# A change to a kernel

A Trainium2 kernel in Tile. Each change is traced through the code before it is run; then its result is given, and at the end why.

## The inputs

From the reference program:

~~~python
D_MODEL = 1024
BATCH = 1
SEQ = 512
DEPTH = 1
N_META = 16
BLOCK = 128
PAD_FRONT = BLOCK - N_META
N_HEADS = 8
QK_NOPE = 64
QK_ROPE = 32
V_DIM = 64
Q_LORA = 256
KV_LORA = 128
ROPE_THETA = 10000.0
ATTN_SCALE = (QK_NOPE + QK_ROPE) ** -0.5
ATTN_WIDTH = N_HEADS * V_DIM
CONV_DIM = 512
CONV_GROUPS = 8
CONV_W = 3
MIX_WIDTH = ATTN_WIDTH + CONV_DIM
IN_COLS = Q_LORA + KV_LORA + QK_ROPE + 3 * CONV_DIM
SPLITS = [Q_LORA, Q_LORA + KV_LORA, Q_LORA + KV_LORA + QK_ROPE,
          Q_LORA + KV_LORA + QK_ROPE + CONV_DIM, Q_LORA + KV_LORA + QK_ROPE + 2 * CONV_DIM]
N_GROUPS = 4
EXPERTS_PER_GROUP = 8
N_EXPERTS = N_GROUPS * EXPERTS_PER_GROUP
TOP_K = 2
D_FF = 256
EPS = 1e-6
NEG_INF = -1e30
kernel_name = "hymba_mla_shortconv_hier_moe"
_drawn_inputs = setup_inputs
def setup_inputs(seed: int = 0) -> dict:
    key = jax.random.key(seed)
    ks = jax.random.split(key, 32)
    f32 = jnp.float32
    def nrm(k, shape, fan_in):
        return jax.random.normal(k, shape, f32) * (fan_in ** -0.5)
    def gain(k, shape):
        return 1.0 + 0.05 * jax.random.normal(k, shape, f32)
    L = DEPTH
    return {
        "x": jax.random.normal(ks[0], (BATCH, SEQ, D_MODEL), f32),
        "positions": jnp.broadcast_to(jnp.arange(SEQ, dtype=jnp.int32), (BATCH, SEQ)),
        "meta_tokens": jax.random.normal(ks[1], (N_META, D_MODEL), f32),
        "pre_mix_norm": gain(ks[2], (L, D_MODEL)),
        "w_in": nrm(ks[3], (L, D_MODEL, IN_COLS), D_MODEL),
        "q_norm": gain(ks[4], (L, Q_LORA)),
        "w_uq": nrm(ks[5], (L, Q_LORA, N_HEADS * (QK_NOPE + QK_ROPE)), Q_LORA),
        "kv_norm": gain(ks[6], (L, KV_LORA)),
        "w_ukv": nrm(ks[7], (L, KV_LORA, N_HEADS * (QK_NOPE + V_DIM)), KV_LORA),
        "conv_w": nrm(ks[8], (L, CONV_W, CONV_DIM), CONV_W),
        "attn_out_norm": gain(ks[9], (L, ATTN_WIDTH)),
        "conv_out_norm": gain(ks[10], (L, CONV_DIM)),
        "w_out": nrm(ks[11], (L, MIX_WIDTH, D_MODEL), MIX_WIDTH),
        "post_mix_norm": gain(ks[12], (L, D_MODEL)),
        "pre_ffn_norm": gain(ks[13], (L, D_MODEL)),
        "w_group_router": nrm(ks[14], (L, D_MODEL, N_GROUPS), D_MODEL),
        "b_group_router": 0.01 * jax.random.normal(ks[15], (L, N_GROUPS), f32),
        "w_expert_router": nrm(ks[16], (L, D_MODEL, N_EXPERTS), D_MODEL),
        "b_expert_router": 0.01 * jax.random.normal(ks[17], (L, N_EXPERTS), f32),
        "w_gate": nrm(ks[18], (L, N_EXPERTS, D_MODEL, D_FF), D_MODEL),
        "w_up": nrm(ks[19], (L, N_EXPERTS, D_MODEL, D_FF), D_MODEL),
        "w_down": nrm(ks[20], (L, N_EXPERTS, D_FF, D_MODEL), D_FF),
        "w_sh_gate": nrm(ks[21], (L, D_MODEL, D_FF), D_MODEL),
        "w_sh_up": nrm(ks[22], (L, D_MODEL, D_FF), D_MODEL),
        "w_sh_down": nrm(ks[23], (L, D_FF, D_MODEL), D_FF),
        "post_ffn_norm": gain(ks[24], (L, D_MODEL)),
    }
def setup_inputs(seed=0):
    import zlib
    import numpy as np
    out = dict(_drawn_inputs(seed))
    spreads = {}
    factors = {'b_group_router': 82.935, 'b_expert_router': 3.627}
    for name, (base, spread) in spreads.items():
        noise = np.random.default_rng([zlib.crc32(name.encode()), seed]).standard_normal(out[name].shape)
        drawn = base * np.exp(spread * noise) if base else spread * noise
        out[name] = __import__('jax').numpy.asarray(drawn.astype(out[name].dtype))
    for name, factor in factors.items():
        out[name] = (out[name] * factor).astype(out[name].dtype)
    return out
~~~

## The kernel

This version passes the check below. Parts that the changes do not touch are left out, as marked.

~~~python
from contextlib import ExitStack
import concourse.bass as bass
import concourse.tile as tile
from concourse import mybir
from concourse.bass import ds
from concourse._compat import with_exitstack
F32 = mybir.dt.float32
F32R = mybir.dt.float32r
BF = mybir.dt.bfloat16
I32 = mybir.dt.int32
AF = mybir.ActivationFunctionType
OP = mybir.AluOpType
AX = mybir.AxisListType
ENG = mybir.EngineType
IOA = bass.IndirectOffsetOnAxis
P = 128
D = 1024
NT = 4
H = 8
SEQ = 512
NMETA = 16
EPS = 1e-6
SCALE = float((64 + 32) ** -0.5)
NE = 32
NP = NE // 2
CAP = 64
BIG = 65536
NEG = -1.0e30
NSLOT = 24
SW = 2056
OVF_AT = 5
HLPAIRS = ((0, 0), (0, 1), (1, 0))
INF = float("inf")
LOG = 0
NBANK = 8
TRACE = None
WARM = 20
AHEAD = 2
OUT_M = 8
K_WO = 1
CONV_FIRST = 12
GLAT = 9.0
OUT_EARLY = 1
LOOK = 3
PIECES = ((0, 512), (512, 768), (768, 1024))
P_ROUTER = 0
P_ROUTE = 1
G_POOL = 3
LAT = 0.13
LAT_FROM_PE = 0.28
LAT_TO_PE = 0.2
GROUPS = ((0, 3), (3, 4))
POOL_M = 4
class Progress:
    def __init__(self):
        self.t = dict.fromkeys(("PE", "DVE", "ACT", "POOL", "SP", "DMA"), 0.0)
        self.seen = {}
    @staticmethod
    def span(ap):
        if ap.space == bass.MemoryType.DRAM:
            return ap.name, 0, 1, 0, 1
        t = ap.tensor
        shape = list(t.shape)
        row = 1
        for q in shape[1:]:
            row *= q
        size = mybir.dt.size(ap.dtype)
        dims = list(ap.ap)
        p0, lo = divmod(int(ap.offset), row)
        hi = lo + 1 + sum(abs(s) * (n - 1) for s, n in dims[1:])
        return ap.name, lo * size, hi * size, p0, p0 + dims[0][1]
    def when(self, ap, write=False, eng="PE"):
        name, lo, hi, p0, p1 = self.span(ap)
        t = 0.0
        for a, b, q0, q1, end, w, e in self.seen.get(name, ()):
            if (w or write) and a < hi and lo < b and q0 < p1 and p0 < q1:
                if e != eng:
                    end += LAT_FROM_PE if e == "PE" else LAT_TO_PE if eng == "PE" else LAT
                elif e != "PE" and not write:
                    end += LAT
                t = max(t, end)
        return t
    def mark(self, ap, end, write, eng=None):
        name, lo, hi, p0, p1 = self.span(ap)
        old = self.seen.get(name, [])
        if write:
            old = [r for r in old if not (lo <= r[0] and r[1] <= hi and p0 <= r[2] and r[3] <= p1)]
        self.seen[name] = old[-60:] + [(lo, hi, p0, p1, end, write, eng)]
    def last(self, tile):
        return max([r[4] for r in self.seen.get(tile.name, ())], default=0.0)
    def cost(self, eng, op, outs, ins):
        n = max(q.free_size() for q in outs + ins)
        psum = any(q.space == bass.MemoryType.PSUM for q in outs + ins)
        if eng == "ACT":
            return 0.06 + n / 1200
        if eng == "POOL":
            return 0.13 + n * (0.0008 if op in ("memset", "iota") else 0.0023 if n > 16 else 0.18)
        if op == "reciprocal":
            return 0.06 + n * 0.006
        fast = op in ("tensor_copy", "tensor_scalar", "memset") and not psum
        return 0.065 + n / (1920 if fast else 960)
    def note(self, eng, op, a, k, cost=None):
        def ap(q):
            return hasattr(q, "tensor") and hasattr(q, "ap")
        k = dict(k)
        outs = [q for q in (k.pop("accum_out", None), k.pop("out", None)) if q is not None]
        a = list(a)
        if not any(True for q in outs if q is not None) or (a and ap(a[0]) and "out" not in k and len(outs) < 2 and op
                                                           not in ("indirect_dma_start",)):
            if a and ap(a[0]):
                outs.append(a.pop(0))
        ins = [q for q in list(a) + list(k.values()) if ap(q)]
# ... lines 113 to 117 left out
        by = "DMA" if "dma" in op else eng
# ... lines 119 to 134 left out
    def __init__(self, real, name, progress):
        self.real, self.name, self.progress = real, name, progress
    def __getattr__(self, op):
        f = getattr(self.real, op)
        def call(*a, **k):
            r = f(*a, **k)
            self.progress.note(self.name, op, a, k)
            return r
        return call
@with_exitstack
def hymba_kernel(ctx: ExitStack, tc: tile.TileContext, xT, xmT, x, meta, cpk, pos, wqkv, wconv, wuq, wukv,
                 wout, we, g_mix, g_ffn, g_post, wr, br, out):
    nc = tc.nc
    cp = ctx.enter_context(tc.tile_pool(name="cp", bufs=1))
    wk = ctx.enter_context(tc.tile_pool(name="wk", bufs=2))
    sl = ctx.enter_context(tc.tile_pool(name="sl", bufs=NSLOT))
    pp = ctx.enter_context(tc.tile_pool(name="pp", bufs=NBANK, space=bass.MemoryType.PSUM))
    dr = ctx.enter_context(tc.tile_pool(name="dr", bufs=1, space=bass.MemoryType.DRAM))
    ctx.enter_context(tc.manual_schedule())
    PR = Progress()
    V, S, G, Y = (Engine(e, n, PR) for e, n in ((nc.vector, "DVE"), (nc.scalar, "ACT"), (nc.gpsimd, "POOL"),
                                                (nc.sync, "SP")))
    T = nc.tensor
    class Slots:
        avail = [0.0] * NSLOT
        keep = NSLOT
        queue = []
        have = {}
    def log(what):
        if LOG:
            print(f"{PR.t['PE']:7.1f} {len(Slots.avail):3d} {Slots.keep:3d} {what} {len(Slots.have)}")
    def slot(name, dt=F32):
        assert Slots.avail, (name, list(Slots.have))
        t = sl.tile([P, SW], dt, name=name, tag="w")
        PR.mark(t, Slots.avail.pop(0), True)
        log("+ " + name)
        return t
    def pump():
        while Slots.queue and len(Slots.avail) > (Slots.keep if Slots.queue[0][3] is None else 1):
            if Slots.queue[0][3] and not Slots.queue[0][3]():
                break
            name, src, n, _ = Slots.queue.pop(0)
            t = slot(f"ld {name}")
            Y.dma_start(t[:, :n] if len(src.shape) == 2 else t[:, :n].rearrange("p (q d) -> p q d", q=2), src)
            Slots.have[name] = t
    def rel(*tiles):
        Slots.avail += [PR.last(t) for t in tiles]
        log(f"- {len(tiles)}")
        pump()
    def keep(n):
        Slots.keep = n
        pump()
    def got(name):
        if name not in Slots.have:
            raise RuntimeError(f"{name} is not loaded: free {len(Slots.avail)}, keep {Slots.keep}")
        return Slots.have.pop(name)
    banks = []
    held = []
    def done(t):
        if t in held:
            return INF
        r = PR.seen.get(t.name, ())
        w = max([q[4] for q in r if q[5]], default=0.0)
        e = max([q[4] for q in r if not q[5]], default=-1.0)
        return e if e >= w else INF
    def bank(name):
        t = pp.tile([P, 512], F32, name=name, tag="ps")
        if len(banks) >= NBANK:
            old = min(banks, key=done)
            assert done(old) < INF, (name, [b.name for b in banks])
            PR.mark(t, done(old), True)
            banks.remove(old)
        banks.append(t)
        return t
    def small(shape, name, dt=F32, bufs=1):
        return wk.tile(shape, dt, name=name, bufs=bufs)
    work = []
    def spawn(gen, prio):
        work.append([prio, len(work), None, gen])
        work.sort(key=lambda w: w[0])
    def run(until=None):
        while work and not (until and until()):
            now = PR.t["PE"]
            best, soon = None, INF
            pump()
            for w in work:
# ... lines 221 to 225 left out
            if best is None:
                raise RuntimeError(f"no work can go on: {[(w[0], w[3].__name__) for w in work]} {cv} {rt} "
                                   f"{len(Slots.avail)} {Slots.keep} {list(Slots.have)} {Slots.queue[:2]}")
            PR.t["PE"] = max(now, soon)
            try:
# ... lines 231 to 233 left out
    def at(*aps):
        return lambda: max(PR.when(a) for a in aps)
    def free_bank(n=1):
        def f():
            if len(banks) + n <= NBANK:
                return 0.0
            return sorted(done(b) for b in banks)[len(banks) + n - NBANK - 1]
        return f
    def room(n):
        return lambda: 0.0 if len(Slots.avail) >= n else INF
    def loaded(*names):
        return lambda: 0.0 if all(n in Slots.have for n in names) else INF
    def flag(d, *names):
        return lambda: 0.0 if all(n in d for n in names) else INF
    def idle(*eng):
        return lambda: max(PR.t[e] for e in eng) - 0.5
    def every(*needs):
        return lambda: max(f() for f in needs)
    def pe(f, cost, o, *ins, **kw):
        f(o, *ins, **kw)
        PR.note("PE", "mm", (o,) + ins, {}, cost)
    def mm(o, l, r, **kw):
        n = r.free_size()
        cost = max(4 * n / 2400, 0.19) if r.dtype == F32 else max(n / 2400, 0.107 if r.dtype == F32R else 0.055)
        pe(T.matmul, cost, o, l, r, **kw)
    def mm3(o, l, r, start=True, stop=True):
        for n, (a, b) in enumerate(HLPAIRS):
            mm(o, l[a], r[b], start=(start and n == 0), stop=(stop and n == 2))
    def cols(o, l, r, n, **kw):
        pe(T.matmul, max(4 * r.free_size() / 2400, 0.19) / n, o, l, r, **kw)
    def tr(o, i, idn=None):
        pe(T.transpose, 0.107, o, i, ident if idn is None else idn)
    def copy(o, i):
        n = o.free_size()
        if max(PR.t["ACT"], PR.t["PE"]) + 0.06 + n / 1200 <= max(PR.t["DVE"], PR.t["PE"]) + 0.065 + n / 960:
            S.activation(o, i, AF.Copy)
        else:
            V.tensor_copy(o, i)
    cv = {"m": 0}
    rt = {}
    t_d = dr.tile([SEQ, D], F32, name="t_d")
    h_d = dr.tile([SEQ, D], F32, name="h_d")
    XW = 514
    ck = cp.tile([P, cpk.shape[1]], F32, name="ck")
    G_PRE, G_Q, G_KV, G_AO, G_CO, C_W = 0, 8, 10, 11, 15, 19
    posi = cp.tile([P, NT], I32, name="posi")
    mt = slot("mt")
    xmr, xmg = (mt[:, D + i * P:D + (i + 1) * P].rearrange("p (k m) -> p k m", k=8) for i in range(2))
    m1 = slot("m1")
    vm, SMs = m1[:, 0:512], m1[:, 512:1024].rearrange("p (c h m) -> p c h m", c=NT, h=8)
    kmT = m1[:, 1024:1280].rearrange("p (h m) -> p h m", h=8)
    junk = m1.bitcast(BF)[:, 2 * 1280:2 * 1280 + D]
    xr = [slot(f"xr{i}") for i in range(2)]
    wq = [slot(f"wq{i}") for i in range(2)]
    for a, b in ((0, 1), (1, 2), (2, 4), (4, 6), (6, 8)):
        i, o = a // 4, a // 4 * 4
        Y.dma_start(wq[i][:, (a - o) * 416:(b - o) * 416], wqkv[:, a * 416:b * 416])
        if a == 0:
            S.dma_start(ck, cpk)
        Y.dma_start(xr[i][:, (a - o) * XW:(b - o) * XW], xT[:, a * XW:b * XW])
        if a == 2:
            Y.dma_start(xmr, xmT.rearrange("p (k m) -> p k m", k=8))
    xs = [slot(f"xs{i}") for i in range(2)]
    xh, xl = [slot(f"xh{i}", F32R) for i in range(2)], [slot(f"xl{i}", F32R) for i in range(2)]
    wqh, wql = [slot(f"wqh{i}", F32R) for i in range(2)], [slot(f"wql{i}", F32R) for i in range(2)]
    for q in range(2):
        Y.dma_start(xs[0][:, q * D:(q + 1) * D], x[q * P:(q + 1) * P, :])
    def queue_load(name, src, n=2048, ok=None):
        Slots.queue.append((name, src, n, ok))
    queue_load("conv0", wconv[0], ok=lambda: True)
    pump()
    Y.dma_start(mt[:NMETA, :D], meta)
    Y.dma_start(posi, pos)
    for q in range(2):
        Y.dma_start(xs[1][:, q * D:(q + 1) * D], x[(2 + q) * P:(3 + q) * P, :])
    queue_load("ukv", wukv, 1024, ok=lambda: True)
    queue_load("uq", wuq, ok=lambda: True)
    pump()
    for i in range(1, 6):
        queue_load(f"conv{i}", wconv[i], ok=lambda i=i: cv["m"] >= 2 * i - 4 and "go" in cv)
    for i in (2, 3, 0, 1):
        queue_load(f"out{i}", wout[:, i * 2048:(i + 1) * 2048],
                   ok=lambda i=i: cv["m"] >= OUT_M and ("att" in cv or i >= 2 and OUT_EARLY))
    pairs = [(j, j + NP) for j in range(NP)]
    for g in [(NE,)] + pairs:
        for i in range(3):
            if g == pairs[-1] and i == 2:
                queue_load("gp", g_post[None, :].to_broadcast([P, D]), D)
                for q in range(2):
                    queue_load(f"hb{q}", h_d[q * 256:(q + 1) * 256, :].rearrange("(q p) d -> p q d", p=P))
                for a, b in PIECES:
                    for e in g:
                        queue_load((e, 2, a), we[e, 2].rearrange("p (h f n) -> p h f n", h=2, f=2)[
                            :, a // 512, :, a % 512:a % 512 + b - a], 2 * (b - a))
                continue
            for e in g:
                queue_load((e, i), we[e, i])
    jp = small([P, P], "jp", I32)
    G.iota(jp, pattern=[[1, P]], base=0, channel_multiplier=-1)
    onesb = cp.tile([P, P], BF, name="onesb")
    V.memset(onesb, 1.0)
    ident = cp.tile([P, P], F32, name="ident")
    V.tensor_scalar(ident, jp, 0.0, None, op0=OP.is_equal)
    identb = cp.tile([P, P], BF, name="identb")
    V.tensor_copy(identb, ident)
    maskb = cp.tile([P, P], BF, name="maskb")
    V.tensor_scalar(maskb, jp, 0.0, NEG, op0=OP.is_gt, op1=OP.mult)
    upb = cp.tile([P, P], BF, name="upb")
    V.tensor_scalar(upb, jp, 0.0, None, op0=OP.is_gt)
    ones = cp.tile([P, 1], F32, name="ones")
    G.memset(ones, 1.0)
    neghalf = cp.tile([P, 16], F32, name="neghalf")
    G.memset(neghalf, -0.5)
    iot = cp.tile([P, SEQ], F32, name="iot")
    G.iota(iot, pattern=[[1, SEQ]], base=0, channel_multiplier=0, allow_small_or_imprecise_dtypes=True)
    iop = iot[:, 0:P]
    invf = cp.tile([P, 16], F32, name="invf")
    for i in range(16):
        G.memset(invf[:, i:i + 1], float(1.0 / (10000.0 ** (2 * i / 32.0))))
    G.memset(m1[:, 1024:1280], 0.0)
    sgn = cp.tile([P, NE], F32, name="sgn")
    G.memset(sgn[:, :NP], -1.0)
    G.memset(sgn[:, NP:], 1.0)
    desc = cp.tile([P, NE], F32, name="desc")
    G.iota(desc, pattern=[[-1, NE]], base=NE, channel_multiplier=0, allow_small_or_imprecise_dtypes=True)
    val = cp.tile([P, 2, NT, 2], F32, name="val")
    G.iota(val[:, :, :, 0], pattern=[[0, 2], [P, NT]], base=-BIG, channel_multiplier=1,
           allow_small_or_imprecise_dtypes=True)
    def rstd(o, ssq, invd):
        n = ssq.free_size()
        v = small([P, 16], "rst", bufs=4)
        V.tensor_scalar(v[:, :n], ssq, invd, EPS, op0=OP.mult, op1=OP.add)
        G.tensor_tensor(o, v[:, :n], neghalf[:, :n], op=OP.pow)
    def split_half(raw, q, name, g=None, lo=None):
        t = slot(name, F32R)
        src, hi = raw[:, q * 1024:(q + 1) * 1024], t.bitcast(F32)[:, :1024]
        if g is None:
            S.activation(t[:, :1024], src, AF.Copy)
            lo = lo or (V if PR.t["DVE"] + 1.2 < PR.t["POOL"] + 2.4 else G)
            lo.tensor_tensor(t[:, 1024:2048], src, hi, op=OP.subtract)
        else:
            S.activation(t[:, :1024], src, AF.Copy, scale=g)
            V.scalar_tensor_tensor(t[:, 1024:2048], src, g, hi, op0=OP.mult, op1=OP.subtract)
        return t
    kvs = slot("kvs", F32R)
    xmhl = kvs[:, 1280:1536].rearrange("p (a k m) -> p a k m", a=2, k=8)
    def xk(k, hl):
        return (xh, xl)[hl][k // 4][:, (k % 4) * XW:(k % 4 + 1) * XW]
    def wqk(k, hl):
        return (wqh, wql)[hl][k // 4][:, (k % 4) * 416:(k % 4 + 1) * 416]
# ... lines 384 to 387 left out
    for k in range(8):
        i, o = k // 4, (k % 4) * XW
        g = ck[:, G_PRE + k:G_PRE + k + 1]
        if k < 2 or k % 2 == 0:
            w0, w1 = (k % 4) * 416, (k % 4 + (1 if k < 2 else 2)) * 416
            S.activation(wqh[i][:, w0:w1], wq[i][:, w0:w1], AF.Copy)
# ... lines 394 to 397 left out
        for t in range(NT):
            mm3(pq[t][:, :416], [xk(k, a)[:, 2 + t * P:2 + (t + 1) * P] for a in range(2)],
                [wqk(k, a) for a in range(2)], k == 0, k == 7)
    V.tensor_tensor(xmg, xmr, ck[:, G_PRE:G_PRE + 8][:, :, None].to_broadcast([P, 8, NMETA]), op=OP.mult)
    V.tensor_copy(xmhl[:, 0], xmg)
    V.tensor_sub(xmhl[:, 1], xmg, xmhl.bitcast(F32)[:, 0])
# ... lines 404 to 406 left out
    ssc = cp.tile([P, NT], F32, name="ssc")
    rc = cp.tile([P, NT], F32, name="rc")
    conv_w, conv_raw = {}, {}
    def conv_split(m):
        if m % 2 == 0:
            conv_raw[m // 2] = got(f"conv{m // 2}")
        conv_w[m] = split_half(conv_raw[m // 2], m % 2, "cw", lo=None if m >= POOL_M else V)
        if m % 2 == 1:
            rel(conv_raw[m // 2])
    def conv_split_gen():
        for m in range(2, 12):
            yield lambda: (INF if m > cv["m"] + AHEAD or not Slots.avail or
                           (m % 2 == 0 and f"conv{m // 2}" not in Slots.have) else
                           max(PR.t["ACT"] - 0.5, PR.when(Slots.have[f"conv{m // 2}"]) if m % 2 == 0 else 0.0))
            conv_split(m)
    def conv_gen():
        cv["h"], cv["l"] = slot("cvh", F32R), slot("cvl", F32R)
        ctmp = slot("ctmp")
        gcS, y, gbS, cvt = ctmp[:, 0:514], ctmp[:, 514:1026], ctmp[:, 1026:1538], ctmp[:, 1538:2050]
        sqa = e2[:, 3 * XW:3 * XW + 512]
        for f in range(4):
            cw = [ck[:, C_W + 3 * f + q:C_W + 3 * f + q + 1] for q in range(3)]
            for kind in range(3):
                m = 3 * f + kind
                parts = ((0, 256), (256, 514)) if kind < 2 else ((2, 514),)
                yield every(flag(conv_w, m), free_bank(len(parts)))
                w = conv_w[m]
                yield at(w)
                ps = [bank("pc") for _ in parts]
                for k in range(8):
                    for q, (a, b) in enumerate(parts):
                        mm3(ps[q][:, :b - a], [w[:, o * 1024 + k * P:o * 1024 + (k + 1) * P] for o in range(2)],
                            [xk(k, o)[:, a:b] for o in range(2)], k == 0, k == 7)
                    yield
                rel(w)
                cv["m"] = m + 1
                for q, (a, b) in enumerate(parts):
                    if kind == 0:
                        V.tensor_tensor(gcS[:, a:b], ps[q][:, :b - a], R[:, 1, a:b], op=OP.mult)
                    elif kind == 1:
                        V.tensor_tensor(u[:, a:b], ps[q][:, :b - a], gcS[:, a:b], op=OP.mult)
                if kind == 1:
                    V.tensor_scalar(y, u[:, 0:512], cw[0], None, op0=OP.mult)
                    V.scalar_tensor_tensor(y, u[:, 1:513], cw[1], y, op0=OP.mult, op1=OP.add)
                    V.scalar_tensor_tensor(y, u[:, 2:514], cw[2], y, op0=OP.mult, op1=OP.add)
                elif kind == 2:
                    V.tensor_tensor(gbS, ps[0], R[:, 0, 2:514], op=OP.mult)
                    V.tensor_tensor(cvt, gbS, y, op=OP.mult)
                    o = slice(f * 512, (f + 1) * 512)
                    S.activation(cv["h"][:, o], cvt, AF.Copy)
                    V.tensor_tensor(cv["l"][:, o], cvt, cv["h"].bitcast(F32)[:, o], op=OP.subtract)
                    S.activation(gbS if f else sqa, cvt, AF.Square)
                    if f:
                        (V if f == 3 else G).tensor_tensor(sqa, sqa, gbS, op=OP.add)
        rel(*xh, *xl, ctmp)
        cv["cv"] = True
        yield every(at(sqa), free_bank())
        ps = bank("pss")
        for c in range(NT):
            mm(ps[:, c:c + 1], sqa[:, c * P:(c + 1) * P], ones, start=True, stop=True)
        V.tensor_copy(ssc, ps[:, :NT])
        rstd(rc, ssc, 1.0 / 512)
        rel(e2)
        cv["rc"] = True
    ssx = cp.tile([P, 16], F32, name="ssx")
# ... lines 472 to 477 left out
    r = cp.tile([P, 5], F32, name="r")
# ... lines 479 to 481 left out
    R = e2[:, 0:2 * XW].rearrange("p (a n) -> p a n", a=2)
# ... lines 483 to 495 left out
    def kh(h):
        return kT[h // 4][:, (h % 4) * 512:(h % 4 + 1) * 512]
    def qh(h):
        return qT[h // 4][:, (h % 4) * 512:(h % 4 + 1) * 512]
    def r_gen():
        yield at(r)
        tr(pqm[:, 256:256 + NMETA], r[:NMETA, 4:5].to_broadcast([NMETA, P]), ident[:NMETA, :NMETA])
        pr = bank("pr")
        for t in range(NT):
            tr(pr[:, t * P:(t + 1) * P], r[:, t:t + 1].to_broadcast([P, P]))
        V.tensor_copy(R[:, 0, 0:2], pqm[:, 270:272])
        V.tensor_copy(R[:, 0, 2:514], pr)
        V.tensor_tensor(R[:, 1], R[:, 0], R[:, 0], op=OP.mult)
        cv["R"] = True
    def krot_gen():
        for h in range(1, H):
            yield idle("POOL")
            G.tensor_copy(kh(h)[64:128], kh(0)[64:128])
        cv["krot"] = True
    def low_gen():
# ... lines 516 to 614 left out
        PI = 3.1415925
# ... lines 616 to 690 left out
    nmm = cp.tile([P, NT, 8], F32, name="nmm")
    steps = [(c, h) for c in range(NT) for h in range(H)]
    OUTP, stat, PTS, A = {}, {}, {}, {}
    sst = cp.tile([P, NT, 4], F32, name="sst")
    def pt(i):
        return A["p"][:, (i % LOOK) * 512:(i % LOOK) * 512 + (steps[i][0] + 1) * P]
    def qk(i):
# ... lines 698 to 702 left out
        if h == 0:
            stat[c] = (small([P, 8], "nm", bufs=2), small([P, 2, 8], "sm", bufs=2))
        nm, sm = stat[c]
        V.tensor_reduce(nm[:, h:h + 1], ps[:, :n], axis=AX.X, op=OP.max, negate=True)
        V.tensor_tensor(nm[:, h:h + 1], nm[:, h:h + 1], nmm[:, c, h:h + 1], op=OP.min)
        S.activation(pt(i), ps[:, :n], AF.Exp, bias=nm[:, h:h + 1], accum_out=sm[:, 0, h:h + 1])
        if h == H - 1:
            pm3 = SMs[:, c]
            V.tensor_tensor(pm3, pm3, nm[:, :, None].to_broadcast([P, 8, NMETA]), op=OP.add)
            S.activation(pm3, pm3, AF.Exp)
            V.tensor_reduce(sm[:, 1, :], pm3, axis=AX.X, op=OP.add)
            V.tensor_add(sm[:, 0, :], sm[:, 0, :], sm[:, 1, :])
            V.reciprocal(sm[:, 1, :], sm[:, 0, :])
            V.tensor_copy(A["ac"].rearrange("p (h d) -> p h d", h=8), sm[:, 1, :, None].to_broadcast([P, 8, 64]))
    def ptr(i):
        c, h = steps[i]
        n = (c + 1) * P
        ps = bank("pT")
        for b in range(c + 1):
            tr(ps[:, b * P:(b + 1) * P], pt(i)[:, b * P:(b + 1) * P])
        PTS[i] = A["t"][:, (i % 4) * 512:(i % 4) * 512 + n]
        copy(PTS[i], ps[:, :n])
    def pv(i):
        c, h = steps[i]
        if h == 0:
            OUTP[c] = bank("pO")
        for b in range(c + 1):
            for q in range(2):
                cols(OUTP[c][q * 64:(q + 1) * 64, (h // 2) * P:(h // 2 + 1) * P],
                     vt[0][:, b * 512 + (h + q) * 64:b * 512 + (h + q + 1) * 64], PTS[i + q][:, b * P:(b + 1) * P], 2,
                     start=(h == 0 and b == 0), stop=False, skip_group_check=True)
    def attn_gen():
        yield every(flag(cv, "meta", "krot"), room(4), lambda: 0.0 if cv["m"] >= CONV_FIRST else INF)
        A["a"], A["b"] = slot("att"), slot("att2")
        A["t"], A["p"] = A["a"], A["b"][:, 0:1536]
        A["ac"], A["m"] = A["b"][:, 1536:2048], m1[:, 1792:1792 + P]
        A["mg"] = [slot("mgh", F32R), slot("mgl", F32R)]
        for i in range(LOOK):
            yield free_bank()
            qk(i)
        for i, (c, h) in enumerate(steps):
            yield every(at(pt(i)), free_bank())
            ptr(i)
            if i + LOOK < len(steps):
                if steps[i + LOOK][1] == H - 1 and steps[i + LOOK][0]:
                    yield flag(cv, ("fin", steps[i + LOOK][0] - 1))
                yield free_bank()
                qk(i + LOOK)
            if h % 2 == 0 and i:
                yield every(at(PTS[i - 2], PTS[i - 1]), free_bank())
                pv(i - 2)
                if h == 0:
                    spawn(finish(c - 1), 1)
        yield at(PTS[i - 1], PTS[i])
        pv(i - 1)
        rel(*kT, *qT, *vt, A["a"])
        cv["att"] = True
        spawn(finish(NT - 1), 1)
    def finish(c):
        ac, pmT, mg = A["ac"], A["m"], A["mg"]
        yield every(at(ac), free_bank(2))
        pb = bank("prb")
        for i in range(4):
            tr(pb[:, i * P:(i + 1) * P], ac[:, i * P:(i + 1) * P])
        S.activation(ac, pb, AF.Copy)
        pb = bank("pmT")
        tr(pb[:, :P], SMs[:, c].rearrange("p h m -> p (h m)"))
        V.tensor_copy(pmT, pb[:, :P])
        yield at(pmT)
        for i in range(4):
            mm(OUTP[c][:, i * P:(i + 1) * P], vm[:, i * P:(i + 1) * P], pmT, start=False, stop=True,
               skip_group_check=True)
        V.tensor_tensor(ac, OUTP[c], ac, op=OP.mult)
        o = slice(c * 512, (c + 1) * 512)
        S.activation(mg[0][:, o], ac, AF.Copy)
        V.tensor_tensor(mg[1][:, o], ac, mg[0].bitcast(F32)[:, o], op=OP.subtract)
        S.activation(ac, ac, AF.Square)
        V.tensor_reduce(pmT, ac.rearrange("p (i n) -> p n i", i=4), axis=AX.X, op=OP.add)
        spawn(attn_out_gen(c, [m[:, o] for m in mg]), 4)
        yield every(at(pmT), free_bank())
        ps = bank("pas")
        mm(ps[:, :1], pmT, ones, start=True, stop=True)
        rstd(sst[:, c, 0:1], ps[:, :1], 1.0 / 512)
        cv["fin", c] = True
        if c == NT - 1:
            rel(A["b"])
    wo = {}
    mixs = []
    def out_split_gen():
        for k in (4, 5, 6, 7, 0, 1, 2, 3):
            n = f"out{k // 2}"
            yield every(loaded(n), room(1 if k % 4 else K_WO), idle("ACT", "DVE"))
            o = G_AO + k if k < 4 else G_CO + k - 4
            wo[k] = split_half(Slots.have[n], k % 2, "wo", ck[:, o:o + 1])
            if k % 2:
                rel(got(n))
    def mix(c):
        return mixs[c // 2][:, (c % 2) * D:(c % 2 + 1) * D]
    def conv_out_gen():
        yield every(flag(cv, "cv"), flag(wo, 4, 5, 6, 7), room(2))
        mixs.extend(slot(f"mix{i}") for i in range(2))
        yield at(cv["h"], cv["l"], *(wo[k] for k in range(4, 8)))
        for c in range(NT):
            for half in range(2):
                yield free_bank()
                ps = bank("pco")
                for k in range(4):
                    mm3(ps, [cv[a][:, k * 512 + c * P:k * 512 + (c + 1) * P] for a in "hl"],
                        [wo[4 + k][:, b * 1024 + half * 512:b * 1024 + (half + 1) * 512] for b in range(2)],
                        k == 0, k == 3)
                    yield
                yield flag(cv, "rc")
                S.activation(mix(c)[:, half * 512:(half + 1) * 512], ps, AF.Copy, scale=rc[:, c:c + 1])
            cv["co", c] = True
        rel(*(wo[k] for k in range(4, 8)), cv["h"], cv["l"])
    tTs = []
    wrt = cp.tile([P, 8 * 36], F32, name="wrt")
    Y.dma_start(wrt, wr)
    brt = cp.tile([1, 36], F32, name="brt")
    Y.dma_start(brt, br[None, :])
    late = {}
    def tT(k, a, b):
        return tTs[k // 4][:, (k % 4) * 512 + a:(k % 4) * 512 + b]
    def late_gen():
        yield every(flag(cv, "cv"), flag(wo, *range(8)), lambda: 0.0 if len(mixs) else INF, room(7))
        late["gb"], late["x0"], late["x1"] = slot("gb"), slot("x0"), slot("x1")
        Y.dma_start(late["gb"][:, :D], g_mix[None, :].to_broadcast([P, D]))
        Y.dma_start(late["gb"][:, D:2 * D], g_ffn[None, :].to_broadcast([P, D]))
        for c in range(NT):
            Y.dma_start(tt(c), x[c * P:(c + 1) * P, :])
        tTs.extend(slot(f"tT{i}") for i in range(2))
        rt["rs"], sh["hs"] = slot("rs"), slot("hs")
        keep(0)
    def tt(c):
        return late[f"x{c // 2}"][:, (c % 2) * D:(c % 2 + 1) * D]
    def attn_out_gen(c, mg):
        yield every(flag(wo, *range(4)), flag(cv, ("co", c)), flag(late, "gb"))
        if c:
            yield flag(cv, ("done", c - 1))
        yield at(*mg, *(wo[k] for k in range(4)))
        ss = small([P, 4], "ss", bufs=2)
        m = mix(c)
        for half in range(2):
            yield free_bank()
            ps = bank("pao")
            for k in range(4):
                mm3(ps, [mg[a][:, k * P:(k + 1) * P] for a in range(2)],
                    [wo[k][:, b * 1024 + half * 512:b * 1024 + (half + 1) * 512] for b in range(2)], k == 0, k == 3)
                yield
            yield flag(cv, ("fin", c))
            o = slice(half * 512, (half + 1) * 512)
            V.scalar_tensor_tensor(m[:, o], ps, sst[:, c, 0:1], m[:, o], op0=OP.mult, op1=OP.add)
            S.activation(junk[:, :512], m[:, o], AF.Square, accum_out=ss[:, half:half + 1])
            (V if c + half >= G_POOL else G).tensor_tensor(m[:, o], m[:, o], late["gb"][:, o], op=OP.mult)
        cv["done", c] = True
        if c == NT - 1:
            keep(1)
            rel(*(wo[k] for k in range(4)), *A["mg"])
            rt["xg"] = slot("xg")
            keep(0)
        spawn(chain_gen(c, ss), 0 if c == NT - 1 else 1)
    def chain_gen(c, ss):
        gb, m = late["gb"], mix(c)
        yield at(ss)
        V.tensor_tensor(ss[:, 2:3], ss[:, 0:1], ss[:, 1:2], op=OP.add)
        rstd(sst[:, c, 1:2], ss[:, 2:3], 1.0 / D)
        yield at(sst[:, c, 1:2], m)
        V.scalar_tensor_tensor(m, m, sst[:, c, 1:2], tt(c), op0=OP.mult, op1=OP.add)
        S.activation(junk, m, AF.Square, accum_out=ss[:, 3:4])
        Y.dma_start(h_d[c * P:(c + 1) * P, :], m)
        yield at(ss[:, 3:4])
        rstd(sst[:, c, 2:3], ss[:, 3:4], 1.0 / D)
        yield at(sst[:, c, 2:3])
        V.scalar_tensor_tensor(tt(c), m, sst[:, c, 2:3], gb[:, D:2 * D], op0=OP.mult, op1=OP.mult)
        Y.dma_start(t_d[c * P:(c + 1) * P, :], tt(c))
        spawn(router_gen(c), 0 if c == NT - 1 else P_ROUTER)
    def router_gen(c):
        for q in range(2):
            yield every(at(tt(c)), free_bank())
            ps = bank("ptT")
            for k in range(4):
                tr(ps[:, k * P:(k + 1) * P], tt(c)[:, (4 * q + k) * P:(4 * q + k + 1) * P])
            S.activation(tTs[q][:, :2048].rearrange("p (k n) -> p k n", k=4)[:, :, c * P:(c + 1) * P],
                         ps.rearrange("p (k n) -> p k n", k=4), AF.Copy)
        cv["tT", c] = True
        if "lg" not in rt:
            yield free_bank()
            rt["lg"] = bank("plg")
            held.append(rt["lg"])
        ps = rt["lg"][:, c * 36:(c + 1) * 36]
        yield at(*(tT(k, c * P, (c + 1) * P) for k in (0, 4)))
        mm(ps, ones[0:1].to_broadcast([1, P]), brt, start=True, stop=False)
        for k in range(8):
            mm(ps, tT(k, c * P, (c + 1) * P), wrt[:, k * 36:(k + 1) * 36], start=False, stop=k == 7)
        cv["lg", c] = True
        if c == NT - 1:
            keep(4)
            rel(*late.values(), *mixs, m1)
            rt["wk"], rt["ys"] = slot("wk"), slot("ys", F32R)
            sh["out"] = [slot(f"sho{i}") for i in range(2)]
            keep(0)
    sh = {}
    def acc(c):
        return sh["out"][c // 2][:, (c % 2) * D:(c % 2 + 1) * D]
    def shared_gen():
        yield every(loaded((NE, 0), (NE, 1)), flag(sh, "hs"))
        w = [got((NE, i)) for i in range(2)]
        hs_ = sh["hs"]
        for c in range(NT):
            yield flag(cv, ("tT", c))
            yield every(at(*w, *(tT(k, c * P, (c + 1) * P) for k in (0, 4))), free_bank(2))
            ps = bank("psh")
            for g in range(4):
                for k in range(8):
                    o = (k % 4) * 512 + (g % 2) * 256 + (g // 2) * P
                    mm(ps[:, g * P:(g + 1) * P], w[k // 4][:, o:o + P], tT(k, c * P, (c + 1) * P),
                       start=(k == 0), stop=(k == 7))
                    yield
            S.activation(hs_[:, c * 512:(c + 1) * 512], ps, AF.Copy)
        yield flag(cv, ("lg", NT - 1))
        rel(*w, *tTs)
        yield every(flag(rt, "exp"), loaded((NE, 2)))
        wd = got((NE, 2))
        hs = hs_[:, :2048].rearrange("p (c f g n) -> p c f g n", c=NT, f=2, g=2)
        for f in range(2):
            S.activation(hs[:, :, f, 0], hs[:, :, f, 0], AF.Silu)
            V.tensor_tensor(hs[:, :, f, 1], hs[:, :, f, 1], hs[:, :, f, 0], op=OP.mult)
        yield at(hs_, wd)
        for c in range(NT):
            for half in range(2):
                yield free_bank(2)
                ps = bank("psd")
                for f in range(2):
                    mm(ps, hs[:, c, f, 1], wd[:, half * 1024 + f * 512:half * 1024 + (f + 1) * 512],
                       start=f == 0, stop=f == 1)
                copy(acc(c)[:, half * 512:(half + 1) * 512], ps)
        rel(hs_, wd)
        sh["done"] = True
    oh = cp.tile([P, 2, NT, NE], BF, name="oh")
    rowp = cp.tile([P, 2, NT], F32, name="rowp")
    rowb = cp.tile([P, 2, NT], F32, name="rowb")
    cnt = cp.tile([P, NE], F32, name="cnt")
    idx = cp.tile([P, NP], I32, name="idx")
    tok = cp.tile([P, NP], F32, name="tok")
    wgt = cp.tile([P, NP], F32, name="wgt")
    sel = cp.tile([P, SEQ], F32R, name="sel")
    def route():
        yield flag(rt, "rs", "lg")
        rs, pos_ = rt["rs"], [0]
        def tmp(*shape):
            n = 1
            for q in shape:
                n *= q
            v = rs[:, pos_[0]:pos_[0] + n]
            pos_[0] += n
            return v if len(shape) == 1 else v.rearrange(
                "p (a b) -> p a b" if len(shape) == 2 else "p (a b c) -> p a b c",
                **dict(zip("abc", shape[:-1])))
        d4 = desc[:, NE - 4:NE]
# ... lines 962 to 965 left out
        for a, b in GROUPS:
            yield flag(cv, ("lg", b - 1))
            if b == NT:
                G.memset(rt["xg"], 0.0)
            c, n, at0 = slice(a, b), b - a, pos_[0]
            lg = rt["lg"][:, :NT * 36].rearrange("p (c e) -> p c e", c=NT)
            lgg, lge = lg[:, c, 0:4], lg[:, c, 4:36]
            def eq(o, src, m, op=OP.is_equal, by=None):
                k = src.shape[2]
                if n == 1 and by is None:
                    V.tensor_scalar(o[:, 0], src[:, 0], m, None, op0=op)
                elif n == 1:
                    V.scalar_tensor_tensor(o[:, 0], src[:, 0], m, by, op0=op, op1=OP.mult)
                else:
                    V.tensor_tensor(o, src, m[:, :, None].to_broadcast([P, n, k]), op=op)
                    if by is not None:
                        V.tensor_tensor(o, o, by[:, None, :].to_broadcast([P, n, k]), op=OP.mult)
            def best(e, x, src, m, by):
                V.tensor_reduce(m, src, axis=AX.X, op=OP.max)
                eq(e, src, m, by=by)
                V.tensor_reduce(x, e, axis=AX.X, op=OP.max)
            wait = (lambda: None) if b == NT else (lambda: idle("DVE"))
            yield wait()
            e4, pen, x = tmp(n, 4), tmp(n, 4), tmp(n)
# ... lines 990 to 1065 left out
    xg, ov = [], {}
    def gather(j):
        G.indirect_dma_start(out=xg[j % 2], out_offset=None, in_=t_d, in_offset=IOA(ap=idx[:, j:j + 1], axis=0),
                             bounds_check=SEQ - 1, oob_is_err=False)
    def xpose(src, dst):
        for q in range(2):
            ps = bank("pxt")
            for k in range(4):
                tr(ps[:, k * P:(k + 1) * P], src[:, (4 * q + k) * P:(4 * q + k + 1) * P])
            S.activation(dst[:, q * 512:(q + 1) * 512], ps, AF.Copy)
    def hidden(ps, w, sg, hd):
        S.activation(sg, ps[:, :256], AF.Silu)
        V.scalar_tensor_tensor(hd, sg, w, ps[:, 256:], op0=OP.mult, op1=OP.mult)
    def hidden_t(hd, ht):
        ps = bank("pht")
        for f in range(2):
            tr(ps[:, f * P:(f + 1) * P], hd[:, f * P:(f + 1) * P])
        S.activation(ht, ps[:, :256], AF.Copy)
    HALF = [slice(half * 512, (half + 1) * 512) for half in range(2)]
    def y_out(ps, y, o):
        S.activation(y[:, o], ps, AF.Copy)
        V.tensor_tensor(y[:, D + o.start:D + o.stop], ps, y.bitcast(F32)[:, o], op=OP.subtract)
    def combine(y, sel, o, c):
        ps = bank("pcb")[:, :o.stop - o.start]
        for a in range(2):
            mm(ps, sel[:, c * P:(c + 1) * P], y[:, a * D + o.start:a * D + o.stop], start=a == 0, stop=a == 1)
        t = acc(c)[:, o]
        V.tensor_tensor(t, ps, t, op=OP.add)
    def col2(ps, l, r, start, stop):
        for q in range(2):
            cols(ps[q * 64:(q + 1) * 64], l[:, q * 64:(q + 1) * 64], r[q], 2, start=start, stop=stop)
    def overflow_tables():
        rs = rt["rs"]
# ... lines 1099 to 1113 left out
        novf = cp.tile([P, 1], I32, name="novf")
# ... lines 1115 to 1126 left out
        eid = cp.tile([P, 16], I32, name="eid")
        V.tensor_copy(eid, ef)
        code = cp.tile([P, 8], F32, name="code")
# ... lines 1130 to 1188 left out
    def pairs_gen():
        ys, wk_ = rt["ys"], rt["wk"]
        xt_ = wk_[:, :D]
        sg, hd, ht = (wk_[:, D + q * 256:D + (q + 1) * 256] for q in range(3))
        yield every(at(xg[0]), free_bank(2))
        xpose(xg[0], xt_)
        gather(2)
        for j, es in enumerate(pairs):
# ... lines 1197 to 1202 left out
            for i in range(2):
# ... lines 1204 to 1208 left out
                for k in range(4):
                    col2(ps, xt_[:, (4 * i + k) * P:(4 * i + k + 1) * P],
                         [w[q][:, k * 512:(k + 1) * 512] for q in range(2)], i + k == 0, i + k == 4)
                if j == OVF_AT and i == 0:
                    keep(5)
                rel(*w)
            hidden(ps, wgt[:, j:j + 1], sg, hd)
            if j == 1:
                yield flag(sh, "done")
            if j and j not in (OVF_AT + 1, NP - 1):
                for c in range(NT):
                    yield every(at(ys), free_bank())
                    combine(ys, sel, HALF[0], c)
            yield every(at(hd), free_bank())
            hidden_t(hd, ht)
            if j and j not in (OVF_AT + 1, NP - 1):
                for c in range(NT):
                    yield free_bank()
                    combine(ys, sel, HALF[1], c)
            V.tensor_scalar(sel, iot, tok[:, j:j + 1], None, op0=OP.is_equal)
            if j + 1 < NP:
                yield every(at(xg[(j + 1) % 2]), free_bank(2))
                xpose(xg[(j + 1) % 2], xt_)
            if j + 3 < NP:
                gather(j + 3)
            if j == NP - 1:
                spawn(last_gen(es), 5)
                return
            yield every(loaded(*((e, 2) for e in es)), free_bank(2))
# ... lines 1238 to 1248 left out
    def down(half, ht, w):
        ps = bank("pdn")
        for f in range(2):
            col2(ps, ht[:, f * P:(f + 1) * P], [w[q][:, f * 512:(f + 1) * 512] for q in range(2)], f == 0, f == 1)
        y_out(ps, rt["ys"], HALF[half])
    def last_gen(es):
        ys, ht = rt["ys"], rt["wk"][:, D + 512:D + 768]
        ss, rf = small([P, len(PIECES) * NT], "ssf"), small([P, NT], "rf")
        var = [small([P, NT], "var", bufs=2) for _ in range(2)]
        jk = small([P, 512], "jk", BF)
        yield every(loaded("gp", "hb0", "hb1"), room(2))
        gp, hb = got("gp"), [got("hb0"), got("hb1")]
        tm = [slot(f"tm{q}") for q in range(2)]
        def tmc(c, o=slice(0, D)):
            return tm[c // 2][:, c % 2 * D:(c % 2 + 1) * D][:, o]
        def square(a, i, c):
            k = i * NT + c
            S.activation(jk[:, :a.free_size()], a, AF.Square, accum_out=ss[:, k:k + 1])
            v = var[i % 2][:, c:c + 1]
            if i:
                V.scalar_tensor_tensor(v, ss[:, k:k + 1], 1.0 / D, var[1 - i % 2][:, c:c + 1], op0=OP.mult, op1=OP.add)
            else:
                V.tensor_scalar(v, ss[:, k:k + 1], 1.0 / D, EPS, op0=OP.mult, op1=OP.add)
            return v
        def post(i, c, o):
            a = acc(c)[:, o]
            yield at(a)
            G.tensor_tensor(tmc(c, o), a, gp[:, o], op=OP.mult)
            square(a, i, c)
        for i, (a, b) in enumerate(PIECES):
            o, n = slice(a, b), b - a
            yield every(loaded(*((e, 2, a) for e in es)), free_bank(2))
            w = [got((e, 2, a)) for e in es]
            last = i == len(PIECES) - 1
            if last:
                yield every(free_bank(NT + 1), at(*(acc(c)[:, o] for c in range(NT))))
                pa = [bank("pca") for c in range(NT)]
                held.extend(pa)
                for c in range(NT):
                    mm(pa[c][:, :n], ident, acc(c)[:, o], start=True, stop=False)
            yield at(*w, ht)
            ps = bank("pdl")
            for f in range(2):
                col2(ps[:, :n], ht[:, f * P:(f + 1) * P], [w[q][:, f * n:(f + 1) * n] for q in range(2)],
                     f == 0, f == 1)
            y_out(ps[:, :n], ys, o)
            rel(*w)
            for c in range(NT):
                yield every(at(ys[:, o], ys[:, D + a:D + b]), free_bank())
                if last:
                    for q in range(2):
                        mm(pa[c][:, :n], sel[:, c * P:(c + 1) * P], ys[:, q * D + a:q * D + b], start=False, stop=q == 1)
                else:
                    combine(ys, sel, o, c)
                    spawn(post(i, c, o), 6)
        for c in range(NT):
            v = square(pa[c][:, :n], i, c)
            V.tensor_tensor(tmc(c, o), pa[c][:, :n], gp[:, o], op=OP.mult)
            G.tensor_tensor(rf[:, c:c + 1], v, neghalf[:, 0:1], op=OP.pow)
        for c in range(NT):
            h = hb[c // 2][:, c % 2 * D:(c % 2 + 1) * D]
            V.scalar_tensor_tensor(h, tmc(c), rf[:, c:c + 1], h, op0=OP.mult, op1=OP.add)
            Y.dma_start(out[c * P:(c + 1) * P, :], h)
    spawn(r_gen(), 0)
    spawn(low_gen(), 1)
    spawn(attn_gen(), 2)
    spawn(conv_split_gen(), 2)
    spawn(out_split_gen(), 3)
    spawn(late_gen(), 3)
    spawn(conv_gen(), 6)
    spawn(conv_out_gen(), 3)
    spawn(route(), P_ROUTE)
    spawn(shared_gen(), 8)
    run()
    return None
def _layout(i):
    import numpy as np
    def cols(w):
        k, n = w.shape
        return np.ascontiguousarray(w.reshape(k // 128, 128, n).transpose(1, 0, 2).reshape(128, -1))
    def feat(g):
        return g.reshape(-1, 128).T
    a = {k: np.asarray(v) for k, v in i.items()}
    x = a["x"][0]
    w_in = a["w_in"][0]
    o = {}
    o["xT"] = cols(np.ascontiguousarray(np.concatenate([a["meta_tokens"][14:16], x]).T))
    o["xmT"] = cols(np.ascontiguousarray(a["meta_tokens"].T))
    o["x"] = np.ascontiguousarray(x)
    o["meta"] = np.ascontiguousarray(a["meta_tokens"])
    cw = a["conv_w"][0].reshape(3, 4, 128).transpose(2, 1, 0).reshape(128, 12)
    o["cpk"] = np.ascontiguousarray(np.concatenate(
        [feat(a["pre_mix_norm"][0]), feat(a["q_norm"][0]), feat(a["kv_norm"][0]), feat(a["attn_out_norm"][0]),
         feat(a["conv_out_norm"][0]), cw], axis=1))
    o["pos"] = np.ascontiguousarray(a["positions"][0].reshape(4, 128).T)
    o["wqkv"] = cols(w_in[:, :416])
    gb, gc, xi = (w_in[:, 416 + 512 * n:928 + 512 * n] for n in range(3))
    tiles = [cols(w[:, f * 128:(f + 1) * 128]) for f in range(4) for w in (gc, xi, gb)]
    o["wconv"] = np.ascontiguousarray(np.stack([np.concatenate(tiles[2 * n:2 * n + 2], axis=1) for n in range(6)]))
    wu = a["w_uq"][0].reshape(256, 8, 96)
    o["wuq"] = cols(np.ascontiguousarray(np.concatenate([wu, wu[:, :, 80:96], wu[:, :, 64:80]], axis=2)
                                         .reshape(256, 1024)))
    wv = a["w_ukv"][0].reshape(128, 8, 128)
    o["wukv"] = np.ascontiguousarray(np.concatenate([wv[:, :, :64].reshape(128, 512), wv[:, :, 64:].reshape(128, 512)],
                                                    axis=1))
# ... lines 1354 to 1363 left out
    o["we"] = we
    for k, n in (("g_mix", "post_mix_norm"), ("g_ffn", "pre_ffn_norm"), ("g_post", "post_ffn_norm")):
        o[k] = np.ascontiguousarray(a[n][0])
    o["wr"] = cols(np.ascontiguousarray(np.concatenate([a["w_group_router"][0], a["w_expert_router"][0]], axis=1)))
    o["br"] = np.concatenate([a["b_group_router"][0], a["b_expert_router"][0]])
    return o
_ORDER = ["xT", "xmT", "x", "meta", "cpk", "pos", "wqkv", "wconv", "wuq", "wukv", "wout", "we", "g_mix", "g_ffn",
          "g_post", "wr", "br"]
def kernel(**inputs):
# ... lines 1373 to 1380 left out
    for name in _ORDER:
        arrays[f"in_{name}_dram"] = lay[name]
        args.append(nc.dram_tensor(f"in_{name}_dram", lay[name].shape, _mybir.dt.from_np(lay[name].dtype),
                                   kind="ExternalInput").ap())
    args.append(nc.dram_tensor("out_0_dram", (SEQ, D), _mybir.dt.float32, kind="ExternalOutput").ap())
# ... lines 1386 to 1390 left out
~~~

## The check

Each version is built for the chip and then run in the instruction-level simulator with its race detector on. The run must end, and the outputs must be finite and agree with the reference within bounds. A version can fail by a data race, a semaphore race, a deadlock, NaN or inf, wrong values, a read of memory that it has not written, or a refusal by the build. The simulator fills memory that was never written with NaN and refuses most reads of bytes that still belong to an earlier tile. Tile gives a tile its slot at its first write; tiles of one tag take their slots in the order in which the code first writes them, while other ready work may be reordered; a deadlock over slots is found when the kernel is built.

## Change 1, to the kernel above

~~~diff
--- before.py
+++ after.py
@@ -40,7 +40,6 @@
 K_WO = 1
 CONV_FIRST = 12
 GLAT = 9.0
-OUT_EARLY = 1
 LOOK = 3
 PIECES = ((0, 512), (512, 768), (768, 1024))
 P_ROUTER = 0
@@ -313,7 +312,7 @@
         queue_load(f"conv{i}", wconv[i], ok=lambda i=i: cv["m"] >= 2 * i - 4 and "go" in cv)
     for i in (2, 3, 0, 1):
         queue_load(f"out{i}", wout[:, i * 2048:(i + 1) * 2048],
-                   ok=lambda i=i: cv["m"] >= OUT_M and ("att" in cv or i >= 2 and OUT_EARLY))
+                   ok=lambda i=i: cv["m"] >= OUT_M and (i >= 2 or "mg" in A))
     pairs = [(j, j + NP) for j in range(NP)]
     for g in [(NE,)] + pairs:
         for i in range(3):
@@ -796,6 +795,7 @@
             wo[k] = split_half(Slots.have[n], k % 2, "wo", ck[:, o:o + 1])
             if k % 2:
                 rel(got(n))
+        keep(0)
     def mix(c):
         return mixs[c // 2][:, (c % 2) * D:(c % 2 + 1) * D]
     def conv_out_gen():
@@ -814,7 +814,16 @@
                 yield flag(cv, "rc")
                 S.activation(mix(c)[:, half * 512:(half + 1) * 512], ps, AF.Copy, scale=rc[:, c:c + 1])
             cv["co", c] = True
+        keep(5)
         rel(*(wo[k] for k in range(4, 8)), cv["h"], cv["l"])
+        late["gb"], late["x0"], late["x1"] = slot("gb"), slot("x0"), slot("x1")
+        Y.dma_start(late["gb"][:, :D], g_mix[None, :].to_broadcast([P, D]))
+        Y.dma_start(tt(0), x[0:P, :])
+        Y.dma_start(late["gb"][:, D:2 * D], g_ffn[None, :].to_broadcast([P, D]))
+        for c in range(1, NT):
+            Y.dma_start(tt(c), x[c * P:(c + 1) * P, :])
+        tTs.extend(slot(f"tT{i}") for i in range(2))
+        keep(0)
     tTs = []
     wrt = cp.tile([P, 8 * 36], F32, name="wrt")
     Y.dma_start(wrt, wr)
@@ -823,16 +832,6 @@
     late = {}
     def tT(k, a, b):
         return tTs[k // 4][:, (k % 4) * 512 + a:(k % 4) * 512 + b]
-    def late_gen():
-        yield every(flag(cv, "cv"), flag(wo, *range(8)), lambda: 0.0 if len(mixs) else INF, room(7))
-        late["gb"], late["x0"], late["x1"] = slot("gb"), slot("x0"), slot("x1")
-        Y.dma_start(late["gb"][:, :D], g_mix[None, :].to_broadcast([P, D]))
-        Y.dma_start(late["gb"][:, D:2 * D], g_ffn[None, :].to_broadcast([P, D]))
-        for c in range(NT):
-            Y.dma_start(tt(c), x[c * P:(c + 1) * P, :])
-        tTs.extend(slot(f"tT{i}") for i in range(2))
-        rt["rs"], sh["hs"] = slot("rs"), slot("hs")
-        keep(0)
     def tt(c):
         return late[f"x{c // 2}"][:, (c % 2) * D:(c % 2 + 1) * D]
     def attn_out_gen(c, mg):
@@ -856,9 +855,9 @@
             (V if c + half >= G_POOL else G).tensor_tensor(m[:, o], m[:, o], late["gb"][:, o], op=OP.mult)
         cv["done", c] = True
         if c == NT - 1:
-            keep(1)
+            keep(3)
             rel(*(wo[k] for k in range(4)), *A["mg"])
-            rt["xg"] = slot("xg")
+            rt["rs"], rt["xg"], sh["hs"] = slot("rs"), slot("xg"), slot("hs")
             keep(0)
         spawn(chain_gen(c, ss), 0 if c == NT - 1 else 1)
     def chain_gen(c, ss):
@@ -1314,7 +1313,6 @@
     spawn(attn_gen(), 2)
     spawn(conv_split_gen(), 2)
     spawn(out_split_gen(), 3)
-    spawn(late_gen(), 3)
     spawn(conv_gen(), 6)
     spawn(conv_out_gen(), 3)
     spawn(route(), P_ROUTE)
~~~

### Trace

1. Hunks, in order.
 - `OUT_EARLY` removed; it was used only in the `out{i}` predicate.
 - `out{i}` predicate: out0/out1 may load once `"mg" in A` instead of once `"att" in cv`. Pool `sl`, tag `w`.
 - `out_split_gen`: `keep(0)` at its end, which opens the queue to entries with `ok` None.
 - `conv_out_gen`: `keep(5)`, the release, five slots (gb, x0, x1, tT0, tT1), six DMAs, `keep(0)`.
 - `late_gen` removed with its wait `every(flag cv, flag wo 0..7, mixs, room(7))`.
 - `attn_out_gen`, c=3: `keep(3)`, slots rs, xg, hs.
 - The `spawn(late_gen(), 3)` line removed.

2. Names. Is `OUT_EARLY` still read in a printed line? The only reader was the replaced predicate. `late`, `tTs` and `tt` are defined textually after `conv_out_gen`, but they are closure names bound before `run()`. `A` is bound before `run()` too, though the first `pump()` runs before `A` exists. The predicate is `cv["m"] >= OUT_M and (i >= 2 or "mg" in A)`: with m=0 it short-circuits before `A`, and m rises only in `conv_gen`, after `A = {}`. The lambda still binds `i` by `i=i`. This closes.

3. Who writes the late tiles before they are read? gb: g_mix into `[:, :D]`, g_ffn into `[:, D:2*D]`. x: row block 0 into `tt(0)`, blocks 1..3 by the loop, so x0 and x1 are both full in `[0:2048]`. `attn_out_gen` still waits on `flag(late, "gb")`, and all loads are issued in the same generator segment without a `yield`, so they precede any reader in code order. tTs are written in `router_gen`, which is spawned by `chain_gen`, after `attn_out_gen`; the list is filled by then. Semaphores follow from the tile accesses. Closed.

4. rs and hs move to the end of c=3, where xg already was. Is one used earlier? `route` waits on `flag(rt, "rs", "lg")`; `shared_gen` waits on `flag(sh, "hs")`; the printed xg memset waits for `cv["lg", 3]`, set by the router of c=3, whose chain is spawned after these slots. `lg` is held from c=0 as before. Part of `route` is left out, but it begins with that wait. Closed.

5. Slots at the c=3 step: `keep(3)` then `rel` of four wo and two mg gives at least 6 free. All out loads have gone, because wo 0..3 exist, so the queue head has `ok` None and `pump` stops at 3. Three slots are taken, then `keep(0)`. At the router's end, `keep(4)` with a release of 3+2+1=6 serves four slots. Both fit whatever was free before.

6. Slots in `conv_out_gen`: `keep(5)` then a release of 4 wo plus cvh and cvl, at least 6 free. If the head is an expert entry, `pump` stops at 5 and the five `slot` calls succeed. Could out0 or out1 be the head, with threshold 1? Tally of the printed names at that stage: m1, kT 2, qT 2, vt 1 (`vt[0]` spans 4*512), e2, cvh, cvl make 9; wo 4..7 make 13; attention's four make 17; mixs 19. The sizes of left-out lists are inferred from `kh`, `qh` and `vt[0]`. Five remain free, so out0 and out1 load as soon as mg exists and leave 3. wo0, wo1, release of out0, wo2, wo3, release of out1 peak at 24 with e2 still held, 23 without. They fit.

7. Does `keep(0)` in `out_split_gen` starve `conv_out_gen`, whose `room(2)` comes after `pump` has eaten everything? That needs all of wo 0..3 to finish first. wo 4..7 come first in the order and may load from m=8. wo 0 needs mg, thus attention, thus m>=12. `conv_gen` sets m=12 and `cv["cv"]` in the same segment, which also releases xh, xl and ctmp. So `conv_out_gen` is ready no later than attention, given wo 4..7. Out0 has yet to arrive by DMA, and each split waits on `idle("ACT", "DVE")`, so mixs are taken first on any plausible choice; the selection lines in `run` are left out.

8. The reverse: does `conv_out_gen` end, and do its `keep(0)`, before wo 0..3 exist? Then `pump` would fill all free slots with expert weights and `room(1)` in `out_split_gen` might never hold, since every `rel` pumps. The old `late_gen` had `flag(wo, *range(8))` against this; that wait is gone. Conv out is 4*2*4*3=96 matmuls of N=512 at 512/2400=0.213 us, about 20 us of tensor time, at priority 3 beneath attention's 2, so it is stretched further. Out0/out1 are 1 MiB each, a few microseconds on the Trainium skill's DMA page, and four splits cost about 0.9 us of ScalarE (0.06+1024/1200) and 1.1 us of VectorE each. `out_split_gen` is spawned before `conv_out_gen` at the same priority. The margin is several-fold, though it rests on the modelled clock and not on a wait.

9. After `keep(0)` from `out_split_gen`: 22 held gives two free, loaded with (NE,0) and (NE,1). The later needs that the change touches are step 6 (exact by its own release) and step 5. Attention's end releases kT, qT, vt and `A["a"]` to experts; `finish` takes no slot. `last_gen` has `room(2)`, as before, once the queue is empty. No starvation beyond step 8.

10. The SP queue: x loads wait for slots whose last users (conv-out matmuls, wo) were issued earlier, and first writes of tT and hs come later than their `slot` calls. Live tiles never exceed 24 in code order, so a queued DMA waits only on earlier code. x is only read, so its reads race with nothing. Closed.

11. Weighing: the riskiest access is the five-slot take in `conv_out_gen`, closed by `keep(5)` before the six-slot `rel`. The remaining doubt is step 8's unguarded order, which would raise "no work can go on" at build; the time margin makes it unlikely. The forecast is that the version passes.

Verdict before the run: it passes the check (chance of passing: 80 in 100).

### Result

The version deadlocked.

~~~text
DeadlockException: Deadlock detected!
Tile ss_2064 (needed by I-2083, InstActivation from kernel.py::139) is waiting for a slot of tag 'ss' (without tag= or offset=, a tile's tag is its name) of pool 'wk' (bufs=2); all of that tag's slots are held by ss_1994, ss_2027.
If the tiles on a line above must be live at the same time, raise bufs= for their tag or give some of them another tag.
  line 1384, in kernel: with _tile.TileContext(nc) as tc:
~~~

## Trying a fix

The message says that ss_2064, first written by the activation I-2083, waits for a slot of tag ss in pool wk, whose bufs=2 are held by ss_1994 and ss_2027. `attn_out_gen` makes one ss per c; `chain_gen` reads it last in `rstd(sst[:, c, 2:3], ss[:, 3:4], 1.0 / D)`. Only ("done", c - 1), set before that chain is spawned, orders the next c. So a third c, likely 2, writes its ss before chain 0 has ended in code order. The change moved the x loads to the end of `conv_out_gen`: chain 0 reads `tt(0)`, so its ss[:, 3:4] likely turns ready later than the matmuls of c=2. A repair must put the last use two chunks back before the new first write. A flag does so for c=2 and c=3; bufs=4 would spend SBUF and leave the run-ahead.

~~~diff
--- before.py
+++ after.py
@@ -839,4 +839,6 @@
         if c:
             yield flag(cv, ("done", c - 1))
+        if c > 1:
+            yield flag(cv, ("ss", c - 2))
         yield at(*mg, *(wo[k] for k in range(4)))
         ss = small([P, 4], "ss", bufs=2)
@@ -872,4 +874,5 @@
         yield at(ss[:, 3:4])
         rstd(sst[:, c, 2:3], ss[:, 3:4], 1.0 / D)
+        cv["ss", c] = True
         yield at(sst[:, c, 2:3])
         V.scalar_tensor_tensor(tt(c), m, sst[:, c, 2:3], gb[:, D:2 * D], op0=OP.mult, op1=OP.mult)
~~~

At most two ss tiles are live in code order, so each new first write waits only on earlier code. The new wait holds no bank and no slot, and chain 0 and chain 1 need nothing from the chunk that waits, so it cannot close a cycle. No space is added. The remaining risks are step 8's unguarded order and slot counts behind the first fault, in lines partly left out. The build evidently traced all generators, which makes a pass likely. Chance of passing: 80 in 100.

The patched version passed the check.

The run confirms that holding chunks 2 and 3 until chain 0 and chain 1 have emitted their last `ss` read cures the fault in the check; the patched version was not run on a chip. It gives up that run-ahead. "A repair must put the last use two chunks back" is too strong: `bufs=4` in `small([P, 4], "ss", bufs=2)` is another place to mend, since NT=4. The readiness times rest on left-out lines of `run`.

## Why change 1 failed

The rule that decides comes from the message and the check: a tag's slot is reused only after its old tile's last access, and a deadlock over slots is found at build. In the passing kernel these lines were protected by timing, not by a wait: `late_gen` issued the gb and x loads without waiting for the last conv-out chunk. The exact order is not printed.

On a chip. The build stops while the instructions are being ordered, so no program exists and nothing reaches a chip.

The trace in hindsight. No step visited `ss`; steps 5, 6, 9 and 10 count only `sl` slots. Step 3 closed the late loads on `flag(late, "gb")`, which shows only that they were issued. It did not ask what their later arrival does to `chain_gen`.

One chunk is 2\*4\*3=24 matmuls, about 5.1 us at 0.213 us. The chunk-2 Square follows the first 12 matmuls of its chunk, so 36 of them, about 7.7 us on the modelled tensor clock, lie between the spawning of chain 0 and that Square. If chain 0's last `ss` read is emitted only after that Square and, with each engine held to its written order by `manual_schedule()`, waits on work behind it, two buffers are too few.

Step 8's doubt about `room(1)` was not met: the exception names slots of `ss`, not "no work can go on". The patched version keeps those lines and passes. Step 9's "No starvation beyond step 8" covers `sl` slots at most, and step 11 was false in leaving step 8's order as the remaining doubt; the forecast that the version passes rested on that.

To carry over. When a change moves loads later that a spawned generator consumes, in a kernel under `manual_schedule()`, where each engine keeps its written order, check every small rotating tag that this generator still reads: count how many tiles of the tag can be live at once, that is, first written before the oldest one's last access is emitted, and compare with `bufs`; with more than `bufs`, ask whether that last access waits on work behind the new first write.
